# A change to a kernel

A Trainium2 kernel in raw Bass. Each change is traced through the code before it is run; then its result is given, and at the end why.

## The inputs

From the reference program:

~~~python
D_MODEL = 1024
BATCH = 1
SEQ = 256
DEPTH = 2
CHUNK = 64
N_MIXERS = 2
RMS_EPS = 1e-6
SWA_WINDOW = 128
SWA_CHUNKS = SWA_WINDOW // CHUNK
A_HEADS = 16
A_KV_HEADS = 4
A_GROUP = A_HEADS // A_KV_HEADS
A_HEAD_DIM = 64
A_Q_DIM = A_HEADS * A_HEAD_DIM
A_KV_DIM = A_KV_HEADS * A_HEAD_DIM
A_QKV_DIM = A_Q_DIM + 2 * A_KV_DIM
B_QK_HEADS = 8
B_V_HEADS = 16
B_HEAD_DIM = 128
B_QK_DIM = B_QK_HEADS * B_HEAD_DIM
B_V_DIM = B_V_HEADS * B_HEAD_DIM
B_CONV_DIM = 2 * B_QK_DIM + B_V_DIM
B_IN_DIM = B_CONV_DIM + B_V_DIM + 2 * B_V_HEADS
CONV_WIDTH = 4
D_FF_DENSE = 2816
N_EXPERTS = 8
TOP_K = 2
D_FF_EXPERT = 3584
kernel_name = 'hybrid_swa_sink_gdn_moe_trunk'
_drawn_inputs = setup_inputs
def setup_inputs(seed: int = 0) -> dict:
    key = jax.random.key(seed)
    ks = jax.random.split(key, 24)
    n_a = (DEPTH + 1) // 2
    n_b = DEPTH // 2
    f32 = jnp.float32
    def w(k, shape, fan_in):
        return jax.random.normal(k, shape, f32) * (fan_in ** -0.5)
    dt = jnp.exp(jax.random.uniform(ks[9], (n_b, B_V_HEADS), f32, np.log(1e-3), np.log(1e-1)))
    return {
        'x': jax.random.normal(ks[0], (BATCH, SEQ, D_MODEL), f32),
        'norm_g': 1.0 + 0.02 * jax.random.normal(ks[1], (DEPTH, 2, D_MODEL), f32),
        'final_norm_g': 1.0 + 0.02 * jax.random.normal(ks[2], (D_MODEL,), f32),
        'attn_w_qkv': w(ks[3], (n_a, D_MODEL, A_QKV_DIM), D_MODEL),
        'attn_b_qkv': 0.02 * jax.random.normal(ks[4], (n_a, A_QKV_DIM), f32),
        'attn_sinks': 0.5 * jax.random.normal(ks[5], (n_a, A_HEADS), f32),
        'attn_w_o': w(ks[6], (n_a, A_Q_DIM, D_MODEL), A_Q_DIM),
        'dn_w_in': w(ks[7], (n_b, D_MODEL, B_IN_DIM), D_MODEL),
        'dn_conv_w': w(ks[8], (n_b, CONV_WIDTH, B_CONV_DIM), CONV_WIDTH),
        'dn_a_log': jnp.log(jax.random.uniform(ks[10], (n_b, B_V_HEADS), f32, 1.0, 16.0)),
        'dn_dt_bias': dt + jnp.log(-jnp.expm1(-dt)),
        'dn_norm_g': 1.0 + 0.02 * jax.random.normal(ks[11], (n_b, B_HEAD_DIM), f32),
        'dn_w_o': w(ks[12], (n_b, B_V_DIM, D_MODEL), B_V_DIM),
        'ffn_w_gate': w(ks[13], (n_a, D_MODEL, D_FF_DENSE), D_MODEL),
        'ffn_w_up': w(ks[14], (n_a, D_MODEL, D_FF_DENSE), D_MODEL),
        'ffn_w_down': w(ks[15], (n_a, D_FF_DENSE, D_MODEL), D_FF_DENSE),
        'moe_w_router': w(ks[16], (n_b, D_MODEL, N_EXPERTS), D_MODEL),
        'moe_w_gate': w(ks[17], (n_b, N_EXPERTS, D_MODEL, D_FF_EXPERT), D_MODEL),
        'moe_w_up': w(ks[18], (n_b, N_EXPERTS, D_MODEL, D_FF_EXPERT), D_MODEL),
        'moe_w_down': w(ks[19], (n_b, N_EXPERTS, D_FF_EXPERT, D_MODEL), D_FF_EXPERT),
    }
def setup_inputs(seed=0):
    import zlib
    import numpy as np
    out = dict(_drawn_inputs(seed))
    spreads = {}
    factors = {}
    for name, (base, spread) in spreads.items():
        noise = np.random.default_rng([zlib.crc32(name.encode()), seed]).standard_normal(out[name].shape)
        drawn = base * np.exp(spread * noise) if base else spread * noise
        out[name] = jnp.asarray(drawn.astype(out[name].dtype))
    for name, factor in factors.items():
        out[name] = (out[name] * factor).astype(out[name].dtype)
    return out
~~~

## The kernel

This version passes the check below. Parts that the changes do not touch are left out, as marked.

~~~python
from contextlib import ExitStack
import numpy as np
import concourse.bass as bass
from concourse import mybir
ALU = mybir.AluOpType
ACT = mybir.ActivationFunctionType
F32 = mybir.dt.float32
F32R = mybir.dt.float32r
I32 = mybir.dt.int32
U32 = mybir.dt.uint32
AX_X = mybir.AxisListType.X
P = 128
SEQ = 256
TB = SEQ // P
D = 1024
KT = D // P
EPS = 1e-6
CHUNK = 64
NCH = SEQ // CHUNK
HEADS, KV_HEADS, HD = 16, 4, 64
QKV = (HEADS + 2 * KV_HEADS) * HD
PAIRS = HEADS // 2
# ... lines 23 to 25 left out
VH = 16
GROUPS = 4
GH = VH // GROUPS
# ... lines 29 to 54 left out
def alibi():
# ... lines 56 to 58 left out
    first = a.copy()
    first[:, :, :CHUNK] = -BIG
    return np.ascontiguousarray(np.stack([first, a]).astype(np.float32).reshape(2, P, PAIRS * P))
def trunk(nc, x, norm_g, final_norm_g, w_qkv, b_qkv, sinks, w_o, w_in, conv_w, a_log, dt_bias, dn_norm_g,
# ... lines 63 to 65 left out
    bank = [b[:, :] for b in psum]
# ... lines 67 to 73 left out
    xhi = at("xhi", 2048, 96, F32R)
    xlo = at("xlo", 2048, 104, F32R)
# ... lines 76 to 78 left out
    S = at("S", GH * BH, 131.875)[:, :].rearrange("p (h d) -> p h d", h=GH)
# ... lines 80 to 82 left out
    qT = at("qT", HEADS * SEQ, W0 + 24)[0:HD, :].rearrange("p (n h q) -> p n h q", n=NCH, h=HEADS)
    kT = at("kT", KV_HEADS * (CHUNK + SEQ), W0 + 40)[0:HD, :].rearrange("p (h t) -> p h t", h=KV_HEADS)
# ... lines 85 to 98 left out
    onhi = at("onhi", 4 * SEQ, W0 + 20, F32R)
    onlo = at("onlo", 4 * SEQ, W0 + 24, F32R)
    prj_v = at("prj_v", TB * 512, W0 + 4)[:, :].rearrange("p (b d) -> p b d", b=TB)
    attnT, wT = eight("attnT", 28), eight("wT", 32)
    cvall = at("cvall", 8 * SEQ, W0 + 36)[:, :].rearrange("p (n f) -> p n f", n=8)
# ... lines 104 to 125 left out
    hTf = at("hTf", KT * SEQ, W0 + 34)[:, :].rearrange("p (k t) -> p k t", k=KT)
# ... lines 127 to 162 left out
    with ExitStack() as ctx:
        def sem(name):
            if name not in sems:
                sems[name] = ctx.enter_context(nc.semaphore(name))
            return sems[name]
        landed = [sem(f"panel_landed{n}") for n in range(RAW)]
        hi_ready, lo_ready, panel_used = sem("hi_ready"), sem("lo_ready"), sem("panel_used")
# ... lines 170 to 196 left out
        PROJ, WO = {}, {}
# ... lines 198 to 202 left out
                n0, half = 2 * QK_DIM + m // 4 * V_DIM + g * 512, m % 2
                panels.append((w_in[half * 512:half * 512 + 512, n0:n0 + 512].rearrange("(k p) n -> p k n", p=P), 4))
        def out_panel(g, h):
            WO[g, h] = len(panels)
            panels.append((dn_w_o[g * 512:g * 512 + 512, h * 512:h * 512 + 512].rearrange("(k p) n -> p k n", p=P), 4))
        for m in range(6):
            project_panel(0, m)
        LIST = []
        for g in range(GROUPS):
            LIST.append(len(panels))
# ... lines 213 to 220 stand in the diff
        EP = FFE // 256 * 3
        assert EP % RAW == 0 and EP % SPLIT == 0
        HEAD = 8
        B_MOE = P_MOE + HEAD
        G1, U1, D0, G2, U2, D1, G3, U3, D2, GN, UN, D3 = 0, 4, 8, 12, 16, 20, 24, 26, 28, 32, 36, 40
        D3_LAST = GN
        def slot(t, n, ring):
            return t[:, (n % ring) * PANEL:(n % ring + 1) * PANEL]
        class Split:
            def __init__(self, one):
                self.one, self.n = one, 0
            def upto(self, n):
                while self.n <= min(n, P_MOE - 1):
                    self.one(self.n, self.n)
                    self.n += 1
        def last_turn(engine):
# ... lines 237 to 245 stand in the diff
            tile = (2 * g + t) if t < 2 else (8 + 2 * g + t - 2) if t < 4 else (16 + 4 * g + t - 4)
            return convw_v[:, w, tile:tile + 1]
        def group_part(g):
            return oall[g % 2]
        def head_src(f):
            b_ = bank[f % 4][0:HD, :]
            return b_.rearrange("p (h t) -> p h t", h=2) if f < 2 else b_.rearrange("p (h n q) -> p h n q", h=2, n=NCH)
        def head_dst(f):
            if f < 2:
                return kT[:, 2 * f:2 * f + 2, CHUNK:]
# ... lines 256 to 258 left out
        def _(sp):
# ... lines 260 to 284 left out
            sp.wait_ge(sem("x_ready"), 2)
# ... lines 286 to 289 left out
            sp.wait_ge(sem("o_done"), TB * GROUPS)
# ... lines 291 to 340 left out
        def _(pool):
# ... lines 342 to 375 left out
            def off_diagonal(g, lv):
                o = off0 if lv % 2 else off1
                if lv >= 3:
                    pool.wait_ge(sem("P_psum"), (g * (LEVELS - 1) + lv - 2) * 2)
                m_ = tb_(f"level{lv}").unsqueeze(1).broadcast_to([P, 8, P])
                pool.tensor_tensor(o, A, m_, ALU.mult).then_inc(sem("off_ready"), 1)
            for g in range(GROUPS):
# ... lines 383 to 397 left out
                for lv in range(3, LEVELS):
                    off_diagonal(g, lv)
# ... lines 400 to 404 left out
                if g + 1 < GROUPS:
# ... lines 406 to 412 left out
        def _(act):
# ... lines 414 to 418 left out
            def hi(n, v):
# ... lines 420 to 422 left out
                act.copy(slot(whi, n, SPLIT), slot(raw, n, RAW)).then_inc(hi_ready, 1)
            hi_panels = Split(hi)
            def split_hi(norm):
                for j in range(4):
                    act.wait_ge(sem("hT_psum"), 4 * norm + j + 1)
                    for k in range(2 * j, 2 * j + 2):
                        i = act.activation(xhi[:, k * SEQ:(k + 1) * SEQ], bank[j][:, k % 2 * SEQ:(k % 2 + 1) * SEQ],
# ... lines 430 to 445 left out
            act.copy(vsh[HD:P, 0, :], qkv[0:HD, 0, QKV - 256:])
            act.copy(vsh[0:HD, 1, :], qkv[HD:P, 0, QKV - 256:])
            act.copy(vsh[HD:P, 1, :], qkv[0:HD, 1, QKV - 256:]).then_inc(sem("vsh_ready"), 1)
            hi_panels.upto(4)
            def heads_sb(f0, f1, step):
                for f in range(f0, f1, step):
                    act.wait_ge(sem("head_psum"), f + 1)
                    act.copy(head_dst(f), head_src(f)).then_inc(sem("head_sb"), 1)
# ... lines 454 to 466 left out
            def probs_T(n):
# ... lines 468 to 470 left out
                for h in range(2):
                    i = act.copy(pT[:, 4 * h:4 * h + 4, :], bank[h].rearrange("p (j c) -> p j c", j=4))
                i.then_inc(sem("pT_ready"), 1)
            def attended_hi(n):
                act.wait_ge(sem("oT_psum"), n + 1)
                o_ = bank[2 + n % 2].rearrange("p (j t) -> p j t", j=PAIRS)
                act.copy(xhi[:, :].rearrange("p (j t) -> p j t", j=PAIRS)[:, :, n * CHUNK:(n + 1) * CHUNK], o_)\
# ... lines 478 to 493 left out
            for c in range(FCH + 1):
                if c < FCH:
# ... lines 496 to 503 left out
                    act.copy(hhi[:, :], bank[2]).then_inc(sem("hhi_ready"), 1)
# ... lines 505 to 507 left out
            act.copy(hhi[:, 0:256], wba[:, :]).then_inc(sem("wba_hi"), 1)
# ... lines 509 to 511 left out
            act.copy(hid[0:2 * VH, 0:SEQ], bank[4][0:2 * VH, 0:SEQ]).then_inc(sem("baT_ready"), 1)
# ... lines 513 to 522 left out
            def gate_sums():
                act.wait_ge(sem("gsum_psum"), 1)
                act.activation(egc, bank[5][:, 0:32], ACT.Exp)
                act.copy(gc, bank[5][:, 0:32]).then_inc(sem("gate_act"), 1)
                act.wait_ge(sem("gate_dve"), 3)
                act.activation(etail, etail, ACT.Exp).then_inc(sem("gate_act"), 1)
            def four(n):
                return bank[n].rearrange("p (n f) -> p n f", n=4)
            def projected(g, part):
                act.wait_ge(panel_used, PROJ[g, 2 * part + 1] + 1)
                for b in range(TB):
                    i = act.activation((group_part(g), prj_v)[part][:, b, :], bank[6 + b], ACT.Copy, scale=rs[:, b:b + 1])
                i.then_inc(sem(("prj_qk_ready", "prj_v_ready")[part]), 1)
# ... lines 536 to 542 stand in the diff
                hi_panels.upto(P_IN + 2 * part + 4)
                if part == 1:
                    gate_sums()
            hi_panels.upto(LIST[0] + 1)
            for g in range(GROUPS):
                more = g + 1 < GROUPS
                def ahead(place):
                    hi_panels.upto(LIST[g] + AHEAD[g][place] - 1)
                for t in range(8):
                    if t % 4 == 0:
                        act.wait_ge(sem("ch_psum"), 2 * g + t // 4 + 1)
                    act.activation(cvall[:, t, :], conv_src(t), ACT.Copy, scale=tap(g, t, 3)).then_inc(sem("tap_ready"), 1)
                act.wait_ge(sem("z_scaled"), g + 1)
# ... lines 556 to 567 left out
                for b in range(TB):
                    i = act.copy(qk[:, 4 * b:4 * b + 4, :], four(4 + b))
# ... lines 570 to 578 left out
                for b in range(TB):
                    i = act.copy(qkT[:, 4 * b:4 * b + 4, :], four(b))
                i.then_inc(sem("qkT_ready"), 1)
                act.wait_ge(sem("qdT_psum"), g + 1)
                for b in range(TB):
                    i = act.copy(qdecT[:, 4 * b:4 * b + 4, :], four(4 + b))
                i.then_inc(sem("qdT_ready"), 1)
                ahead(2)
                for lv in range(1, LEVELS):
                    u = g * (LEVELS - 1) + lv - 1
                    for b in range(TB):
                        act.wait_ge(sem("P_psum"), 2 * u + b + 1)
                        act.copy(Pm[:, 4 * b:4 * b + 4, :], four(2 + b)).then_inc(sem("P_ready"), 1)
                    if lv < LEVELS - 1:
                        v_ = g * (LEVELS - 2) + lv - 1
                        for b in range(TB):
                            act.wait_ge(sem("T_psum"), 2 * v_ + b + 1)
                            act.copy(T[:, 4 * b:4 * b + 4, :], four(b)).then_inc(sem("T_ready"), 1)
                    if more and lv == 1:
                        projected(g + 1, 1)
                    ahead(2 + lv)
                act.wait_ge(sem("wT_psum"), g + 1)
                for b in range(TB):
                    i = act.copy(wT[:, 4 * b:4 * b + 4, :], four(4 + b))
                i.then_inc(sem("wT_ready"), 1)
                for b in range(TB):
                    act.wait_ge(sem("v_psum"), g * TB + b + 1)
                    act.copy(vnew, bank[2].rearrange("p (h d) -> p h d", h=GH)).then_inc(sem("v_ready"), 1)
# ... lines 607 to 613 left out
            outputs_hi(GROUPS - 1)
            hi_panels.upto(P_MOE - 1)
            for j in range(4):
                act.wait_ge(sem("hT_psum"), 13 + j)
                act.copy(hTf[:, 2 * j:2 * j + 2, :], bank[j].rearrange("p (k t) -> p k t", k=2)).then_inc(sem("hTf_ready"), 1)
            for b in range(TB):
                act.wait_ge(sem("h2_ready"), b + 1)
                act.copy(h2hi[:, b, :], H3[:, b, :]).then_inc(sem("h2hi_ready"), 1)
            def ehi(n, done):
                act.wait_ge(landed[n % RAW], done * (16 * EP // RAW) + 16 * (n // RAW + 1))
                act.wait_ge(panel_used, done * EP + (n - SPLIT + 1))
                act.copy(slot(whi, n, SPLIT), slot(raw, n, RAW)).then_inc(hi_ready, 1)
# ... lines 626 to 630 left out
            def hidden_hi(u, wide_):
                act.wait_ge(sem("ehT_psum"), u + 1)
                for h in range(2 if wide_ else 1):
                    i = act.copy(ehhi[:, h * 512:(h + 1) * 512], bank[6 + h])
                i.then_inc(sem("ehhi_ready"), 1)
            def picked_rows(done):
                for h in range(2):
                    act.wait_ge(sem("pick_psum"), done + (h + 1))
                    act.copy(picked[:, h * 512:(h + 1) * 512], bank[6 + h]).then_inc(sem("picked_ready"), 1)
            def gathered_hi(done):
                for h in range(2):
                    act.wait_ge(sem("gath_psum"), done + (h + 1))
                    act.copy(xhi[:, h * 512:(h + 1) * 512], bank[6 + h]).then_inc(sem("gxhi_ready"), 1)
            def output_hi(used):
                act.wait_ge(panel_used, used)
                for h in range(2):
                    i = act.copy(yhi[:, h * 512:(h + 1) * 512], bank[4 + h])
                i.then_inc(sem("yhi_ready"), 1)
            def body(it, last):
# ... lines 650 to 662 left out
                act.copy(selT[:, :], bank[6][:, 0:256]).then_inc(sem("selT_ready"), 1)
# ... lines 664 to 702 left out
        def _(dve):
# ... lines 704 to 708 left out
            def lo(n, v):
                dve.wait_ge(hi_ready, v + 1)
                dve.tensor_tensor(slot(wlo, n, SPLIT), slot(raw, n, RAW), slot(whi, n, SPLIT).bitcast(F32),
                                  ALU.subtract).then_inc(lo_ready, 1)
            lo_panels = Split(lo)
            def norm(n, g_, h_):
# ... lines 715 to 719 left out
                dve.wait_ge(sem("rs_ready"), n + 1 + 3 * GROUPS)
# ... lines 721 to 724 left out
            def split_lo(norm):
                for j in range(4):
                    dve.wait_ge(sem("xhi_ready"), 4 * norm + j + 1)
                    for k in range(2 * j, 2 * j + 2):
                        s_ = slice(k * SEQ, (k + 1) * SEQ)
                        i = dve.scalar_tensor_tensor(out=xlo[:, s_], in0=bank[j][:, k % 2 * SEQ:(k % 2 + 1) * SEQ],
                                                     scalar=gcol[:, norm * KT + k:norm * KT + k + 1],
                                                     in1=xhi[:, s_].bitcast(F32), op0=ALU.mult, op1=ALU.subtract)
                    i.then_inc(sem("xlo_ready"), 1)
            def add_y(used, nth):
                for h in range(2):
# ... lines 736 to 739 left out
                    i.then_inc(sem("x_ready"), 1)
# ... lines 741 to 749 left out
            for c in range(3):
# ... lines 751 to 754 left out
                for b in range(TB):
                    s_ = slice(QKV_COLS[c], QKV_COLS[c] + 512)
# ... lines 757 to 768 left out
            def largest(n):
# ... lines 770 to 779 left out
                dve.tensor_tensor(es[n], sink8, mx[n], ALU.subtract).then_inc(sem("max_ready"), 1)
# ... lines 781 to 792 left out
            def attended_lo(n):
                dve.wait_ge(sem("oThi_ready"), n + 1)
                x3 = xlo[:, :].rearrange("p (j t) -> p j t", j=PAIRS)[:, :, n * CHUNK:(n + 1) * CHUNK]
                h3 = xhi[:, :].bitcast(F32).rearrange("p (j t) -> p j t", j=PAIRS)[:, :, n * CHUNK:(n + 1) * CHUNK]
                dve.tensor_tensor(x3, bank[2 + n % 2].rearrange("p (j t) -> p j t", j=PAIRS), h3, ALU.subtract)\
# ... lines 798 to 814 left out
            for c in range(FCH + 1):
                if c < FCH:
# ... lines 817 to 819 left out
                    for b in range(TB):
                        s_ = slice(b * 256, b * 256 + 256)
# ... lines 822 to 826 left out
                    dve.tensor_tensor(hlo[:, :], bank[2], hhi[:, :].bitcast(F32), ALU.subtract)\
# ... lines 828 to 832 left out
            dve.tensor_tensor(hlo[:, 0:256], wba[:, :], hhi[:, 0:256].bitcast(F32), ALU.subtract).then_inc(sem("wba_lo"), 1)
# ... lines 834 to 836 left out
            for b in range(TB):
                i = dve.tensor_scalar(ba[:, b * 32:(b + 1) * 32], bank[4][:, SEQ + b * 32:SEQ + (b + 1) * 32], rs[:, b:b + 1], None, ALU.mult)
# ... lines 839 to 856 left out
            dve.tensor_tensor(etail, bank[5][:, 32:64], gc, ALU.subtract).then_inc(sem("gate_dve"), 1)
# ... lines 858 to 860 left out
            dve.wait_ge(loads, 48)
            w3 = wr.rearrange("p (k e) -> p k e", k=KT)
            dve.tensor_tensor(w3, w3, gcol[:, 3 * KT:4 * KT].unsqueeze(2).broadcast_to([P, KT, NE]), ALU.mult)
            dve.memset(ranks[:, :], 0.0).then_inc(sem("router_ready"), 1)
            def z_scaled(g):
                dve.wait_ge(panel_used, PROJ[g, 5] + 1)
                dve.wait_ge(sem("ch_psum"), 2 * g + 1)
                for b in range(TB):
                    i = dve.tensor_scalar(group_part(g)[:, b, :], bank[6 + b], rs[:, b:b + 1], None, ALU.mult)
                i.then_inc(sem("z_scaled"), 1)
            def outputs_lo(g):
# ... lines 872 to 878 stand in the diff
                    s_ = X[:, b, h * 512:(h + 1) * 512]
                    i = dve.tensor_tensor(s_, s_, bank[first_bank(b, h)], ALU.add)
                return i
            def conv_taps(g, half):
                for w in (2, 1, 0):
                    s_ = 3 - w
                    for t in range(4 * half, 4 * half + 4):
                        if w == 2:
                            dve.wait_ge(sem("tap_ready"), 8 * g + t // 2 * 2 + 2)
                        i = dve.scalar_tensor_tensor(out=cvall[:, t, s_:], in0=conv_src(t)[:, 0:SEQ - s_],
                                                     scalar=tap(g, t, w), in1=cvall[:, t, s_:], op0=ALU.mult, op1=ALU.add)
                    if w:
                        link(i)
                i.then_inc(sem("conv_ready"), 1)
            lo_panels.upto(LIST[0] + 1)
            z_scaled(0)
            for g in range(GROUPS):
                def ahead(place):
                    lo_panels.upto(LIST[g] + AHEAD[g][place] - 1)
                conv_taps(g, 0)
                if g:
                    outputs_lo(g - 1)
# ... lines 901 to 906 stand in the diff
                for b in range(TB):
                    col = gc[:, b * VH + g * GH:b * VH + g * GH + GH].unsqueeze(2).broadcast_to([P, GH, P])
                    i = dve.tensor_tensor(E[:, 4 * b:4 * b + 4, :], bank[b].rearrange("p (n f) -> p n f", n=4), col, ALU.subtract)
                link(i)
                i = dve.scalar_tensor_tensor(out=E, in0=E, scalar=-1.0, in1=E, op0=ALU.mult, op1=ALU.min)
                i.then_inc(sem("dec_ready"), 1)
                dve.wait_ge(sem("qk_ready"), g + 1)
                dve.wait_ge(sem("rs_ready"), 3 + 3 * g + 1)
                r3 = r8.rearrange("p (b n) -> p b n", b=TB)
                link(dve.tensor_scalar(r3[:, :, 0:2], r3[:, :, 0:2], BH ** -0.5, None, ALU.mult))
                dve.tensor_tensor(qk, qk, r8.unsqueeze(2).broadcast_to([P, 8, P]), ALU.mult).then_inc(sem("qkn_ready"), 1)
                dve.wait_ge(sem("back_psum"), 2 * g + 2)
                for b in range(TB):
                    be = beta[:, b * VH + g * GH:b * VH + g * GH + GH].unsqueeze(2).broadcast_to([P, GH, P])
# ... lines 921 to 928 stand in the diff
                def shared(b, m):
                    kk = bank[2 + b].rearrange("p (k m f) -> p k m f", k=2, m=2)[:, :, m, :]
                    return kk.unsqueeze(2).broadcast_to([P, 2, 2, P])
                def by_pairs(t, b):
                    return t[:, 4 * b:4 * b + 4, :].rearrange("p (k r) f -> p k r f", r=2)
                for b in range(TB):
                    i = dve.tensor_tensor(by_pairs(A, b), shared(b, 1), by_pairs(EB, b), ALU.mult)
                i.then_inc(sem("A_ready"), 1)
                dve.wait_ge(sem("A_ready"), g + 1)
                level0 = tb_("level0").unsqueeze(1).broadcast_to([P, GH, P])
                eye = ident.unsqueeze(1).broadcast_to([P, GH, P])
# ... lines 940 to 947 left out
                for b in range(TB):
                    dve.wait_ge(sem("TT0_psum"), 2 * g + b + 1)
                    dve.tensor_tensor(TT[:, 4 * b:4 * b + 4, :], eye, bank[b].rearrange("p (n f) -> p n f", n=4), ALU.subtract)\
                        .then_inc(sem("TT0_ready"), 1)
                for b in range(TB):
                    t_ = T[:, 4 * b:4 * b + 4, :]
                    dve.tensor_tensor(t_, eye, t_, ALU.subtract).then_inc(sem("T1_ready"), 1)
                ahead(2)
                for lv in range(1, LEVELS):
                    u = g * (LEVELS - 1) + lv - 1
                    for b in range(TB):
                        dve.wait_ge(sem("dTT_psum"), 2 * u + b + 1)
                        t_ = TT[:, 4 * b:4 * b + 4, :]
                        if lv == 1:
# ... lines 962 to 969 stand in the diff
                        dve.wait_ge(sem("s_psum"), g + 1)
                        dve.tensor_copy(S, bank[3].rearrange("p (h d) -> p h d", h=GH)).then_inc(sem("S_ready"), 1)
                    elif g + 1 < GROUPS:
                        z_scaled(g + 1)
                    dve.wait_ge(sem("rs_ready"), 3 + 3 * g + 2 + b)
                    o3 = otmp[b][:, :].rearrange("p (h d) -> p h d", h=GH)
                    link(dve.tensor_tensor(o3, bank[b].rearrange("p (h d) -> p h d", h=GH),
                                           r8[:, 4 * b:4 * b + 4].unsqueeze(2).broadcast_to([P, GH, BH]), ALU.mult))
                    z_ = group_part(g)[:, b, :]
                    dve.wait_ge(sem("zg_ready"), g + 1)
                    dve.tensor_tensor(z_, z_, otmp[b][:, :], ALU.mult).then_inc(sem("o_done"), 1)
                    if b == 0:
# ... lines 982 to 989 stand in the diff
            i.then_inc(sem("ms_ready"), 1)
            dve.memset(selT[:, :].bitcast(F32), 0.0).then_inc(sem("selT_ready"), 1)
            for h in range(2):
                i = dve.memset(bank[4 + h], 0.0)
            i.then_inc(sem("zeroed"), 1)
            dve.wait_ge(gain_loaded, 16)
            dve.wait_ge(sem("rs_ready"), 4 + 3 * GROUPS)
            for b in range(TB):
                dve.scalar_tensor_tensor(out=H3[:, b, :], in0=X[:, b, :], scalar=rs[:, b:b + 1], in1=gain3[:, :],
                                         op0=ALU.mult, op1=ALU.mult).then_inc(sem("h2_ready"), 1)
            for b in range(TB):
                dve.wait_ge(sem("h2hi_ready"), b + 1)
                i = dve.tensor_tensor(h2lo[:, b, :], H3[:, b, :], h2hi[:, b, :].bitcast(F32), ALU.subtract)
            i.then_inc(sem("h2lo_ready"), 1)
            def elo(n, done):
                dve.wait_ge(hi_ready, done * EP + (n + 1))
                dve.tensor_tensor(slot(wlo, n, SPLIT), slot(raw, n, RAW), slot(whi, n, SPLIT).bitcast(F32),
                                  ALU.subtract).then_inc(lo_ready, 1)
            def hidden(u, used, wide_):
                dve.wait_ge(sem("esil_ready"), u + 1)
                dve.wait_ge(panel_used, used)
                for h in range(2 if wide_ else 1):
                    s_ = slice(h * 512, (h + 1) * 512)
                    i = dve.tensor_tensor(ehid[:, s_], bank[2 + h], esil[:, s_], ALU.mult)
                i.then_inc(sem("ehid_ready"), 1)
            def hidden_lo(u, wide_):
                dve.wait_ge(sem("ehhi_ready"), u + 1)
                for h in range(2 if wide_ else 1):
                    s_ = slice(h * 512, (h + 1) * 512)
                    i = dve.tensor_tensor(ehlo[:, s_], bank[6 + h], ehhi[:, s_].bitcast(F32), ALU.subtract)
# ... lines 1020 to 1024 left out
            def gathered_lo(done):
                for h in range(2):
                    dve.wait_ge(sem("gxhi_ready"), done + (h + 1))
                    s_ = slice(h * 512, (h + 1) * 512)
                    dve.tensor_tensor(xlo[:, s_], bank[6 + h], xhi[:, s_].bitcast(F32), ALU.subtract)\
                        .then_inc(sem("gxlo_ready"), 1)
            def output_lo(it):
                dve.wait_ge(sem("yhi_ready"), it + 1)
                for h in range(2):
                    s_ = slice(h * 512, (h + 1) * 512)
                    i = dve.tensor_tensor(ylo[:, s_], bank[4 + h], yhi[:, s_].bitcast(F32), ALU.subtract)
# ... lines 1036 to 1106 left out
            link(dve.tensor_tensor(e2[:, 0:2], t3[:, :, 1], t3[:, :, 0], ALU.subtract))
# ... lines 1108 to 1126 left out
            for b in range(TB):
                s_ = slice(b * NE, (b + 1) * NE)
                i = dve.tensor_scalar(cmb[:, b, 1:NE + 1], oh1[:, s_], gt[:, b:b + 1], None, ALU.mult)
            link(i)
            for b in range(TB):
                s_ = slice(b * NE, (b + 1) * NE)
# ... lines 1133 to 1151 left out
        def _(pe):
            def triple(ps, lhs_hi, lhs_lo, n, cols, start, stop):
                wh, wl = slot(whi, n, SPLIT)[:, cols], slot(wlo, n, SPLIT)[:, cols]
                pe.matmul(ps, lhs_hi, wh, start=start, stop=False)
                pe.matmul(ps, lhs_hi, wl, start=False, stop=False)
                return pe.matmul(ps, lhs_lo, wh, start=False, stop=stop)
            def xT(k, b):
                s_ = slice(k * SEQ + b * P, k * SEQ + (b + 1) * P)
                return xhi[:, s_], xlo[:, s_]
            def use(n):
                pe.wait_ge(lo_ready, n + 1)
            def wide_panel(n, half, outs):
                use(n)
                for b in range(TB):
                    for k in range(4):
# ... lines 1167 to 1169 left out
                        i = triple(outs[b], *xT(kt, b), n, slice(k * 512, (k + 1) * 512), kt == 0, kt == KT - 1)
                i.then_inc(panel_used, 1)
                return n + 1
            def narrow_panel(n, outs, norm=None):
                use(n)
                for b in range(TB):
                    for k in range(KT):
                        if norm is not None and b == 0 and k % 2 == 0:
                            pe.wait_ge(sem("xlo_ready"), 4 * norm + k // 2 + 1)
                        i = triple(outs[b], *xT(k, b), n, slice(k * 256, (k + 1) * 256), k == 0, k == KT - 1)
                i.then_inc(panel_used, 1)
                return n + 1
            def row_half(n, b, lhs, first, last):
                use(n)
                for k in range(2):
                    for h in range(2):
                        i = triple(bank[4 + 2 * b + h], *lhs(k, b), n, slice(k * 1024 + h * 512, k * 1024 + (h + 1) * 512),
                                   first and k == 0, last and k == 1)
                return i
            def last_rows(n, lhs):
                use(n)
                for h in range(2):
                    for b in range(TB):
                        for k in range(2):
                            i = triple(bank[4 + 2 * b + h], *lhs(k, b), n, slice(k * 1024 + h * 512, k * 1024 + (h + 1) * 512),
# ... lines 1195 to 1202 left out
            def transposed(h_, norm):
                for j in range(4):
                    if norm == 0:
                        pe.wait_ge(x_late if j >= 2 else x_loaded, 16)
                    else:
                        pe.wait_ge(sem("x_ready"), 2 * (norm - 1) + j // 2 + 1)
                    for kk in range(2):
                        for b in range(TB):
                            k = 2 * j + kk
                            i = pe.transpose(bank[j][:, kk * SEQ + b * P:kk * SEQ + (b + 1) * P],
                                             h_[:, b, k * P:(k + 1) * P], ident)
                    i.then_inc(sem("hT_psum"), 1)
            def keep_clock(count, o_):
                for _ in range(count):
                    pe.matmul(o_, spare[:, 0:P], spare[:, :], start=True, stop=True)
            pe.wait_ge(sem("spare_ready"), 1)
            keep_clock(10, bank[7])
# ... lines 1220 to 1224 left out
            keep_clock(14, bank[7])
            def heads_T(f0, f1):
                for f in range(f0, f1):
                    if f >= 4:
                        pe.wait_ge(sem("head_sb"), f - 3)
                    for m in range(2):
                        col = (HEADS + 2 * f + m) * HD if f < 2 else (2 * f - 4 + m) * HD
                        for b in range(TB):
                            i = pe.transpose(bank[f % 4][0:HD, m * SEQ + b * P:m * SEQ + (b + 1) * P],
# ... lines 1234 to 1245 left out
            def scores(n_, j0, j1):
                if n_ >= 2:
                    pe.wait_ge(sem("score_sb"), n_ - 1)
                for j in range(j0, j1):
                    o_ = bank[6 - 2 * (n_ % 2) + j // 4][:, j % 4 * P:(j % 4 + 1) * P]
                    i = pe.matmul(o_, qT[:, n_, 2 * j:2 * j + 2, :].rearrange("p h q -> p (h q)"),
# ... lines 1252 to 1298 left out
            def hT(k, b):
                s_ = slice(k * SEQ + b * P, k * SEQ + (b + 1) * P)
                return hhi[:, s_], hlo[:, s_]
            for c in range(FCH + 1):
# ... lines 1303 to 1308 left out
                if c < FCH:
                    pe.wait_ge(sem("hid_ready"), c + 1)
                    for k in range(2):
                        for b in range(TB):
                            i = pe.transpose(bank[2][:, k * SEQ + b * P:k * SEQ + (b + 1) * P],
# ... lines 1314 to 1316 left out
            def beta_decay():
                pe.wait_ge(sem("xlo_ready"), 12)
                pe.wait_ge(sem("wba_lo"), 1)
                o_ = bank[4][0:2 * VH, 0:SEQ]
                for k in range(KT):
                    s_, x_ = slice(k * 2 * VH, (k + 1) * 2 * VH), slice(k * SEQ, (k + 1) * SEQ)
                    pe.matmul(o_, hhi[:, s_], xhi[:, x_], start=k == 0, stop=False)
                    pe.matmul(o_, hlo[:, s_], xhi[:, x_], start=False, stop=False)
                    i = pe.matmul(o_, hhi[:, s_], xlo[:, x_], start=False, stop=k == KT - 1)
                i.then_inc(sem("baT_psum"), 1)
            def beta_decay_T():
                pe.wait_ge(sem("baT_ready"), 1)
                for b in range(TB):
                    i = pe.transpose(bank[4][:, SEQ + b * 2 * VH:SEQ + (b + 1) * 2 * VH], hid[0:2 * VH, b * P:(b + 1) * P],
                                     ident[0:2 * VH, 0:2 * VH])
                i.then_inc(sem("ba_psum"), 1)
            def gate_sums():
                pe.wait_ge(sem("gate_dve"), 2)
                pe.wait_ge(tab_loaded, 16)
                for m, name in enumerate(("tri", "ones")):
                    i = pe.matmul(bank[5][:, m * 32:(m + 1) * 32], tb_(name), g32, start=True, stop=True)
                i.then_inc(sem("gsum_psum"), 1)
            def project(g, i):
                m, b = divmod(i, 2)
                nn = PROJ[g, m]
# ... lines 1342 to 1348 stand in the diff
                if b == 0:
                    use(nn)
                if m < 2:
                    for k in range(KT):
                        if g == 0 and i == 0 and k % 2 == 0:
                            pe.wait_ge(sem("xlo_ready"), 8 + k // 2 + 1)
                        i_ = triple(bank[6 + b][:, m * 256:(m + 1) * 256], *xT(k, b), nn, slice(k * 256, (k + 1) * 256),
                                    k == 0, k == KT - 1)
                else:
                    for k in range(4):
                        kt = m % 2 * 4 + k
                        i_ = triple(bank[6 + b], *xT(kt, b), nn, slice(k * 512, (k + 1) * 512), kt == 0, kt == KT - 1)
                if b == 1:
                    i_.then_inc(panel_used, 1)
            def output(g, i, o_):
                h, b = divmod(i, 2)
                nn = WO[g, h]
                if b == 0:
# ... lines 1367 to 1385 stand in the diff
            def outputs_T(g):
                pe.wait_ge(sem("o_done"), TB * (g + 1))
                for f in range(2):
                    for kk in range(2):
                        for b in range(TB):
                            i = pe.transpose(bank[f][:, kk * SEQ + b * P:kk * SEQ + (b + 1) * P],
                                             group_part(g)[:, b, (2 * f + kk) * P:(2 * f + kk + 1) * P], ident)
                    i.then_inc(sem("on_psum"), 1)
            for i in range(12):
                if i == 4:
                    keep_clock(15, bank[0])
                project(0, i)
                if i == 1:
                    beta_decay()
                if i == 2:
                    beta_decay_T()
                if i == 7:
                    gate_sums()
            pe.wait_ge(sem("gate_act"), 4)
            for g in range(GROUPS):
                done = [0]
                def filling(place):
                    for k in range(done[0], FILLED[g][place]):
# ... lines 1409 to 1415 stand in the diff
                            project(g + 1, k if k < 4 else k - 2 if k < 10 else k - 4)
                    done[0] = max(done[0], FILLED[g][place])
                for half in range(2):
                    pe.wait_ge(sem(("prj_qk_ready", "prj_v_ready")[half]), g + 1)
                    for t in range(4 * half, 4 * half + 4):
                        src = (group_part(g), prj_v)[half]
                        for b in range(TB):
                            i = pe.transpose(conv_src(t)[:, b * P:(b + 1) * P], src[:, b, t % 4 * P:(t % 4 + 1) * P], ident)
                    i.then_inc(sem("ch_psum"), 1)
# ... lines 1425 to 1436 stand in the diff
                        i = pe.transpose(bank[4 + b][:, t * P:(t + 1) * P], cvall[:, t, b * P:(b + 1) * P], ident)
                i.then_inc(sem("back_psum"), 1)
                filling(2)
                pe.wait_ge(sem("gm_ready"), g + 1)
                if g:
                    pe.wait_ge(sem("onlo_ready"), 2 * g)
                for b in range(TB):
                    i = pe.matmul(bank[b], tb_("ones"), gm[:, 4 * b:4 * b + 4, :], start=True, stop=True)
                i.then_inc(sem("R_psum"), 1)
                pe.wait_ge(sem("convs_ready"), 2 * g + 2)
                for t in range(4):
# ... lines 1448 to 1479 left out
                for lv in range(1, LEVELS):
                    u = g * (LEVELS - 1) + lv - 1
                    o = off0 if lv % 2 else off1
                    pe.wait_ge(sem("off_ready"), u + 1)
                    for b in range(TB):
                        if lv == 1:
# ... lines 1486 to 1492 left out
                    filling(6 + lv)
                    for b in range(TB):
                        pe.wait_ge(sem("P_ready"), 2 * u + b + 1)
                        if lv > 1:
                            pe.wait_ge(sem("T_ready"), 2 * (g * (LEVELS - 2) + lv - 2) + b + 1)
# ... lines 1498 to 1503 left out
                    if lv < LEVELS - 1:
# ... lines 1505 to 1516 left out
                for b in range(TB):
                    pe.wait_ge(*((sem("S_ready"), g + 1) if b else (sem("wT_ready"), g + 1)))
                    for h in range(GH):
                        o_ = bank[2][:, h * P:(h + 1) * P]
                        m = 4 * b + h
                        i = pe.matmul(o_, TT[:, m, :], vb[:, m, :], start=True, stop=b == 0)
                        if b:
                            i = pe.matmul(o_, wT[:, m, :], S[:, h, :], start=False, stop=True)
                    i.then_inc(sem("v_psum"), 1)
                    pe.wait_ge(sem("v_ready"), g * TB + b + 1)
                    if b == 0:
                        for h in range(GH):
                            i = pe.matmul(bank[3][:, h * P:(h + 1) * P], ktail[:, h, :], vnew[:, h, :], start=True, stop=True)
                        i.then_inc(sem("s_psum"), 1)
                    for h in range(GH):
                        o_ = bank[b][:, h * P:(h + 1) * P]
                        m = 4 * b + h
                        i = pe.matmul(o_, attnT[:, m, :], vnew[:, h, :], start=True, stop=b == 0)
# ... lines 1535 to 1547 stand in the diff
                if k % 2 == 0:
                    pe.wait_ge(sem("hTf_ready"), k // 2 + 1)
                for b in range(TB):
                    i = pe.matmul(bank[6 + b][:, 0:NE], hTf[:, k, b * P:(b + 1) * P], wr[:, k * NE:(k + 1) * NE],
                                  start=k == 0, stop=k == KT - 1)
            i.then_inc(sem("logit_psum"), 1)
            keep_clock(28, bank[1])
            pe.wait_ge(sem("masks_ready"), 1)
            pe.matmul(bank[0][:, 0:3 * NE], tb_("tri"), own, start=True, stop=False)
            pe.matmul(bank[0][:, 0:3 * NE], tb_("ones"), earlier, start=False, stop=True).then_inc(sem("rank_psum"), 1)
            keep_clock(5, bank[1])
            pe.wait_ge(sem("h2lo_ready"), 1)
            def gxT(k):
                return xhi[:, k * P:(k + 1) * P], xlo[:, k * P:(k + 1) * P]
            def gate_up(n0, done, first, end):
                for j in range(first, end):
# ... lines 1564 to 1566 left out
                    for k in range(2):
                        kt = 2 * i + k
                        for h in range(2):
                            at_ = k * 1024 + h * 512
                            last = triple(bank[2 * m + h], *gxT(kt), n, slice(at_, at_ + 512), kt == 0, kt == KT - 1)
                    last.then_inc(panel_used, 1)
            def gate_up_half(n0, done, first, end):
                for j in range(first, end):
# ... lines 1575 to 1577 left out
                    for k in range(4):
                        kt = 4 * i + k
                        last = triple(bank[2 * m], *gxT(kt), n, slice(k * 512, (k + 1) * 512), kt == 0, kt == KT - 1)
                    last.then_inc(panel_used, 1)
            def down(n0, done, u, m0, m1, first, last):
                pe.wait_ge(sem("ehlo_ready"), u + 1)
                for m in range(m0, m1):
                    n = n0 + m
                    pe.wait_ge(lo_ready, done * EP + (n + 1))
                    for k in range(2):
                        s_ = slice((2 * m + k) * P, (2 * m + k + 1) * P)
                        for h in range(2):
                            i = triple(bank[4 + h], ehhi[:, s_], ehlo[:, s_], n, slice(k * 1024 + h * 512, k * 1024 + (h + 1) * 512),
# ... lines 1591 to 1597 left out
            def pick(tokens):
                pe.wait_ge(sem("sel_ready"), tokens + 1)
                for h in range(2):
                    s_ = slice(h * 512, (h + 1) * 512)
# ... lines 1602 to 1605 left out
            def gather(done):
                for h in range(2):
                    pe.wait_ge(sem("picked_ready"), done + (h + 1))
                    for k in range(4):
                        d_ = slice((4 * h + k) * P, (4 * h + k + 1) * P)
                        i = pe.transpose(bank[6 + h][:, k * P:(k + 1) * P], picked[:, d_], ident)
                    i.then_inc(sem("gath_psum"), 1)
            def scatter(k):
                b, h = divmod(k, 2)
                s_, t_ = slice(h * 512, (h + 1) * 512), selT[:, b * P:(b + 1) * P]
# ... lines 1616 to 1657 left out
            keep_clock(4, bank[1])
            gather(0)
            keep_clock(6, bank[1])
# ... lines 1661 to 1678 left out
def kernel(**inputs):
# ... lines 1680 to 1691 left out
    args.append(nc.dram_tensor("out_0_dram", (1, SEQ, D), F32, kind="ExternalOutput").ap())
# ... lines 1693 to 1695 left out
~~~

## The check

Each version is built for the chip and then run in the instruction-level simulator with its race detector on. The run must end, and the outputs must be finite and agree with the reference within bounds. A version can fail by a data race, a semaphore race, a deadlock, NaN or inf, wrong values, a read of memory that it has not written, or a refusal by the build. The simulator fills memory that was never written with NaN and refuses most reads of bytes that still belong to an earlier tile.

## Change 1, to the kernel above

~~~diff
--- before.py
+++ after.py
@@ -213,8 +213,10 @@
             for m in range(6):
                 if g + 1 < GROUPS:
                     project_panel(g + 1, m)
-                if g and m in (1, 3):
-                    out_panel(g - 1, m // 2)
+                if g == 1 and m in (1, 3):
+                    out_panel(0, m // 2)
+                if g == GROUPS - 1 and m < 4:
+                    out_panel(1 + m // 2, m % 2)
         for h in range(2):
             out_panel(GROUPS - 1, h)
         P_MOE = len(panels)
@@ -237,9 +239,11 @@
             again = engine.value_load(npass[0:1, 0:1], min_val=0, max_val=1)
             return again * NE + (NE - 1)
         FILLED = ((2, 3, 4, 5, 6, 7, 7, 8, 9, 10, 11, 12, 12, 12), (2, 3, 4, 5, 6, 8, 9, 10, 11, 12, 13, 14, 15, 16),
-                  (2, 3, 4, 5, 6, 8, 9, 10, 11, 12, 13, 14, 15, 16), (0, 0, 1, 2, 3, 4, 4, 4, 4, 4, 4, 4, 4, 4))
-        AHEAD = ((4, 5, 6, 6, 7, 7, 8, 8, 9, 9), (4, 5, 6, 7, 8, 8, 9, 9, 10, 11), (4, 5, 6, 7, 8, 8, 9, 9, 10, 11),
-                 (3, 3, 4, 4, 4, 4, 4, 4, 4, 4))
+                  (2, 3, 4, 5, 6, 7, 7, 8, 9, 10, 11, 12, 12, 12), (2, 2, 3, 4, 5, 6, 6, 6, 6, 6, 6, 6, 6, 6))
+        AHEAD = ((4, 5, 6, 6, 7, 7, 8, 8, 9, 9), (4, 5, 6, 7, 8, 8, 9, 9, 10, 11), (4, 5, 6, 6, 7, 7, 8, 8, 9, 9),
+                 (4, 4, 5, 5, 6, 6, 6, 6, 6, 6))
+        def gated(g):
+            return (xhi[:, 0:4 * SEQ], xlo[:, 0:4 * SEQ]) if g == GROUPS - 2 else (onhi[:, :], onlo[:, :])
         def conv_src(t):
             return bank[(4, 5, 2, 3)[t // 2]][:, t % 2 * SEQ:(t % 2 + 1) * SEQ]
         def tap(g, t, w):
@@ -536,7 +540,7 @@
             def outputs_hi(g):
                 for f in range(2):
                     act.wait_ge(sem("on_psum"), 2 * g + f + 1)
-                    act.copy(onhi[:, f * 512:(f + 1) * 512], bank[f]).then_inc(sem("onhi_ready"), 1)
+                    act.copy(gated(g)[0][:, f * 512:(f + 1) * 512], bank[f]).then_inc(sem("onhi_ready"), 1)
             for part in range(2):
                 hi_panels.upto(P_IN + 2 * part + 3)
                 projected(0, part)
@@ -872,7 +876,8 @@
                 for f in range(2):
                     dve.wait_ge(sem("onhi_ready"), 2 * g + f + 1)
                     s_ = slice(f * 512, (f + 1) * 512)
-                    dve.tensor_tensor(onlo[:, s_], bank[f], onhi[:, s_].bitcast(F32), ALU.subtract).then_inc(sem("onlo_ready"), 1)
+                    hi_, lo_ = gated(g)
+                    dve.tensor_tensor(lo_[:, s_], bank[f], hi_[:, s_].bitcast(F32), ALU.subtract).then_inc(sem("onlo_ready"), 1)
             def add_outputs(g, h, first_bank):
                 dve.wait_ge(panel_used, WO[g, h] + 1)
                 for b in range(TB):
@@ -901,6 +906,8 @@
                 else:
                     lo_panels.upto(LIST[0] + 2)
                 conv_taps(g, 1)
+                if g == GROUPS - 1:
+                    add_outputs(1, 0, lambda b, h: 6 + b).then_inc(sem("outputs_added"), 1)
                 dve.wait_ge(sem("qk_squares"), g + 1)
                 dve.tensor_reduce(ss8, qkT, AX_X, ALU.add).then_inc(sem("qk_sums"), 1)
                 dve.wait_ge(sem("R_psum"), g + 1)
@@ -921,8 +928,10 @@
                     i = dve.tensor_tensor(vb[:, 4 * b:4 * b + 4, :], bank[2 + b].rearrange("p (n f) -> p n f", n=4), be, ALU.mult)
                 i.then_inc(sem("vb_ready"), 1)
                 ahead(0)
-                if g:
-                    add_outputs(g - 1, 0, lambda b, h: 6 + b).then_inc(sem("outputs_added"), 1)
+                if g == 1:
+                    add_outputs(0, 0, lambda b, h: 6 + b).then_inc(sem("outputs_added"), 1)
+                if g == GROUPS - 1:
+                    add_outputs(1, 1, lambda b, h: 6 + b).then_inc(sem("outputs_added"), 1)
                 ahead(1)
                 dve.wait_ge(sem("EB_ready"), g + 1)
                 dve.wait_ge(sem("kk_psum"), g + 1)
@@ -962,8 +971,10 @@
                             dve.wait_ge(sem("TT0_ready"), 2 * g + b + 1)
                         dve.tensor_tensor(t_, t_, bank[4 + b].rearrange("p (n f) -> p n f", n=4), ALU.subtract)\
                             .then_inc(sem("TT_ready"), 1)
-                    if g and lv == 3:
-                        add_outputs(g - 1, 1, lambda b, h: 6 + b).then_inc(sem("outputs_added"), 1)
+                    if g == 1 and lv == 3:
+                        add_outputs(0, 1, lambda b, h: 6 + b).then_inc(sem("outputs_added"), 1)
+                    if g == GROUPS - 1 and lv == 1:
+                        add_outputs(2, 0, lambda b, h: 6 + b).then_inc(sem("outputs_added"), 1)
                     ahead(2 + lv)
                 for b in range(TB):
                     if b == 0:
@@ -982,8 +993,10 @@
                         ahead(9)
             outputs_lo(GROUPS - 1)
             lo_panels.upto(P_MOE - 1)
+            add_outputs(GROUPS - 2, 1, lambda b, h: 6 + b).then_inc(sem("outputs_added"), 1)
+            dve.wait_ge(sem("outputs_added"), 2 * (GROUPS - 1))
             for h in range(2):
-                add_outputs(GROUPS - 1, h, lambda b, h: 4 + 2 * b + h).then_inc(sem("x_ready"), 1)
+                add_outputs(GROUPS - 1, h, lambda b, h: 2 + 2 * b + h).then_inc(sem("x_ready"), 1)
             dve.wait_ge(sem("x_ready"), 6)
             for b in range(TB):
                 i = dve.tensor_tensor_reduce(H3[:, b, :], X[:, b, :], X[:, b, :], 1.0, 0.0, ALU.mult, ALU.add, ms[:, b:b + 1])
@@ -1342,7 +1355,7 @@
                 if i == 0 and g:
                     pe.wait_ge(sem("z_scaled"), g)
                 if i in (4, 8):
-                    if g < 2:
+                    if g != 2:
                         pe.wait_ge(sem(("prj_qk_ready", "prj_v_ready")[i // 4 - 1]), g + 1)
                     else:
                         pe.wait_ge(sem("outputs_added"), 2 * (g - 2) + i // 4)
@@ -1367,19 +1380,21 @@
                     use(nn)
                 for k in range(4):
                     s_ = slice(k * SEQ + b * P, k * SEQ + (b + 1) * P)
-                    i_ = triple(o_, onhi[:, s_], onlo[:, s_], nn, slice(k * 512, (k + 1) * 512), k == 0, k == 3)
+                    i_ = triple(o_, gated(g)[0][:, s_], gated(g)[1][:, s_], nn, slice(k * 512, (k + 1) * 512), k == 0, k == 3)
                 if b == 1:
                     i_.then_inc(panel_used, 1)
             def output_between(g, i):
                 if i == 0:
                     pe.wait_ge(sem("onlo_ready"), 2 * g + 2)
-                    if g + 2 < GROUPS:
-                        pe.wait_ge(sem("prj_qk_ready"), g + 3)
+                    if g == 0:
+                        pe.wait_ge(sem("prj_qk_ready"), 3)
+                    elif g == 1:
+                        pe.wait_ge(sem("z_scaled"), GROUPS)
                     else:
-                        pe.wait_ge(sem("z_scaled"), g + 2)
+                        pe.wait_ge(sem("outputs_added"), 4)
                 if i == 2:
-                    if g + 2 < GROUPS:
-                        pe.wait_ge(sem("prj_v_ready"), g + 3)
+                    if g == 0:
+                        pe.wait_ge(sem("prj_v_ready"), 3)
                     else:
                         pe.wait_ge(sem("outputs_added"), 2 * g + 1)
                 output(g, i, bank[6 + i % 2])
@@ -1409,7 +1424,9 @@
                         if g == 0:
                             project(1, k)
                         elif g == GROUPS - 1:
-                            output_between(g - 1, k)
+                            output_between(1 + k // 4, k % 4)
+                        elif g == 2:
+                            project(3, k)
                         elif k in (4, 5, 10, 11):
                             output_between(g - 1, k - 4 if k < 6 else k - 8)
                         else:
@@ -1425,12 +1442,9 @@
                 filling(0)
                 if g == GROUPS - 1:
                     pe.wait_ge(sem("z_scaled"), GROUPS)
-                    keep_clock(5, bank[6])
                 if g:
                     outputs_T(g - 1)
                 filling(1)
-                if g == GROUPS - 1:
-                    keep_clock(14, bank[6])
                 pe.wait_ge(sem("convs_ready"), 2 * g + 1)
                 for t in range(4):
                     for b in range(TB):
@@ -1535,13 +1549,14 @@
                         if b:
                             i = pe.matmul(o_, qdecT[:, m, :], S[:, h, :], start=False, stop=True)
                     i.then_inc(sem("o_psum"), 1)
-            pe.wait_ge(sem("outputs_added"), 2 * (GROUPS - 1))
-            keep_clock(14, bank[6])
+            output_between(GROUPS - 2, 2)
             outputs_T(GROUPS - 1)
-            keep_clock(4, bank[6])
+            output_between(GROUPS - 2, 3)
             pe.wait_ge(sem("onlo_ready"), 2 * GROUPS)
+            pe.wait_ge(sem("S_ready"), GROUPS)
+            pe.wait_ge(sem("v_ready"), TB * GROUPS)
             for i in range(4):
-                output(GROUPS - 1, i, bank[4 + 2 * (i % 2) + i // 2])
+                output(GROUPS - 1, i, bank[2 + 2 * (i % 2) + i // 2])
             transposed(X, 3)
             pe.wait_ge(sem("router_ready"), 1)
             for k in range(KT):
~~~

### Trace

1. Inventory, in diff order.
 - Panel list: WO[1,*] and WO[2,*] all move to g=3.
 - FILLED and AHEAD rows 2 and 3 change. New `gated(g)` gives the low 1024 columns of xhi/xlo for g=2, and onhi/onlo otherwise.
 - `outputs_hi`, `outputs_lo` and `output` use `gated`.
 - DVE: adds for (1,0), (1,1) and (2,0) at three places in g=3; (2,1) after the loop, then a wait `outputs_added` ≥ 6; final adds use banks 2+2b+h.
 - PE `project` gate becomes `g != 2`; `output_between` gets new waits; `filling` gets new dispatch.
 - keep_clock calls are removed. The tail becomes output_between(2,2), outputs_T(3), output_between(2,3), then three waits, then outputs into banks 2 to 5.

2. Panel order against use order. Let L = LIST[3]. The g=1 list is unchanged, g=2 has six projections, and g=3 has WO10=L, WO11=L+1, WO20=L+2, WO21=L+3. WO30=L+4 and WO31=L+5 follow, so P_MOE is unchanged. PE in g=2 runs `project(3,k)` for k=0..11. In g=3, `output_between(1 + k // 4, k % 4)` for k=0..5 gives (1,0..3),(2,0),(2,1), and the tail gives (2,2),(2,3), then group 3. Consumption matches the list, so `panel_used` thresholds mean the intended panels.

3. Count of `outputs_added`: add(0,0)→1, add(0,1)→2, add(1,0)→3, add(1,1)→4, add(2,0)→5, add(2,1)→6. The waits are project(2,4)≥1, project(2,8)≥2, (1,2)≥3, (2,0)≥4, (2,2)≥5, and the DVE wait ≥6. Each asks for exactly the preceding reader of banks 6 and 7. Only DVE increments it, in order.

4. Does `project(3,·)` keep banks 6 and 7 safe? i=0 waits `z_scaled` 3, the read of group 2's z. i=4 waits `prj_qk_ready` 4 and i=8 waits `prj_v_ready` 4. No output lies between them in g=2 any more, so those are the right readers. FILLED[2] equals FILLED[0], with k=7 at place 7 (lv 1) and k=8 at place 8. ACT calls `projected(g + 1, 1)` at lv 1, ahead of lv 2. No cycle.

5. Does projected(3,0) overwrite oall[1] while outputs_T(1) reads it? It waits for PROJ[3,1] used, which is k=3 at filling(2), and outputs_T(1) precedes filling(1) on PE. The Trainium skill's tensor-engine page states that matmuls start and complete in program order, so the transposes are over.

6. xhi/xlo as group 2's operand. Last readers are project(3,11) on PE in g=2. ACT writes xhi after `on_psum` 5 and 6, raised by later transposes on the same PE queue. DVE writes xlo after `onhi_ready`. Both are ordered behind those reads. Dtype is F32R as onhi is, and columns 0:1024 fit in 2048; `bitcast` on such slices appears elsewhere. PE reads only after `onlo_ready` 6 in output_between(2,0).

7. onhi/onlo hold group 1 until k=3 of g=3. Group 2 no longer writes them. Group 3's write waits `on_psum` 7, behind output(1,3) on PE. Whether some left-out tile aliases W0+20..28 late in a group cannot be seen; the printed prj_v at +4 and attnT at +28 do not overlap.

8. Start of g=3 on PE. filling(0) runs k=0,1 and waits `onlo_ready` 4 (done in g=2) and `z_scaled` 4. DVE z_scaled(3) in g=2's tail needs ch_psum 7, and both ch_psum halves come before filling(0). It also needs PROJ[3,5], used by place 11. WO10 is split already, since AHEAD[2] ends at 9, three panels past six. No cycle.

9. Splitting capacity. SPLIT is left out, but 42 % SPLIT is 0, and unchanged AHEAD[0] ends at 9 while only 6 panels of that group are consumed, so SPLIT is at least 3. Take 3.
 - Place 0 asks 4 panels, needing 1 consumed: k=1 at filling(0).
 - Place 2 asks 5, needing 2: k=3 at filling(3).
 - Place 4 asks 6, needing 3: k=5 at filling(5), before the levels.
 So WO21, WO30 and WO31 are split before the tail. This also answers whether output_between(2,2), standing before outputs_T(3), could wait for a lo split that DVE does only after outputs_lo(3): no, WO21 came at ahead(0).

10. Cycles in g=3.
 - k=2 at filling(2) waits 3, from DVE after conv_taps(3,1); that chain needs outputs_T(2) and ch_psum 8, both earlier on PE.
 - add(1,1) needs k=3 at filling(3); the former version's add(2,0) stood at this DVE point and needed filling(3) too.
 - k=4 at filling(4) waits 4 from that point; formerly PE waited at filling(4) for the same point.
 - add(2,0) at lv 1 needs k=5 at filling(5), before lv 1.
 The placement of fillings 3 to 5 is left out, but the dependencies coincide with earlier ones.

11. Read-after-write on X within DVE. The Trainium skill's vector-engine page warns that the drain does not order a same-engine read after a write.
 - add(1,0) waits WO10 used, and PE had waited `outputs_added` 2.
 - add(1,1) follows a PE wait of 3.
 - add(2,0) follows a PE wait of 4, covering add(1,0).
 - add(2,1) follows a wait of 5, covering add(1,1).
 - Group 3's adds have no such PE wait for 6, and the new `dve.wait_ge(sem("outputs_added"), 2 * (GROUPS - 1))` supplies it.

12. Tail banks. outputs_T(3) writes banks 0 and 1 after `o_done` 8. output_between(2,2) and (2,3) write 6 and 7 after wait 5. Final outputs i=0..3 write banks 2,4,3,5, and DVE reads 2+2b+h: h=0 gives 2,4 and h=1 gives 3,5. Matched.
 - Bank 2's last reader is vnew: `v_ready` 8 is waited.
 - Bank 3's is the S copy: `S_ready` 4 is waited.
 - Banks 4 and 5 were read for wT, and `wT_ready` 4 was waited before the v loop.
 Correct addends follow.

13. After that, transposed(X,3) writes banks 0,1 after x_ready 5, with `onlo_ready` 8 already waited, and banks 2,3 after x_ready 6, behind both final adds. Logits go to banks 6,7; add(2,1) precedes x_ready 5 through the DVE wait on 6. The memset of banks 4,5 follows the DVE wait on x_ready 6. The PSUM page's bank-collision hazard is closed for each pair.

14. Removed keep_clock calls carried no increment, and the old PE wait on 6 guarded bank 6 for keep_clock, now gone. `z_scaled` ≥ 4 remains before outputs_T(2). Additions to X keep the order group 0,1,2,3 per half, so values are unchanged.

15. Weighing: the riskiest new access is the final matmuls into banks 2 and 3, closed by the `v_ready` 8 and `S_ready` 4 waits; next is xhi's reuse, closed by `on_psum` behind project(3,11). The residual doubt is aliasing in left-out allocation lines. The forecast is a pass.

Verdict before the run: it passes the check (chance of passing: 86 in 100).

### Result

The version passed the check. It also gave the right result on a Trainium2 chip.

## Why change 1 passed

A near version failed with a data race:

~~~text
RaceCondition: Single-core race (core 0)
READ(X_54) without proper synchronization with prior op WRITE(X_54) which is DVE instruction #474, but this READ is only synchronized with DVE instructions through #473.
Prior Instruction I-3258 : DVE TensorTensor wait:S[panel_used]>=73 out=[dt.float32@X_54_set+512:[[2048, 128], [1, 512]]] in=[dt.float32@X_54_set+512:[[2048, 128], [1, 512]], dt.float32@bank6_set:[[512, 128], [1, 512]]] op=AluOpType.add 
Current Instruction I-3264 : DVE TensorTensor wait:S[panel_used]>=75 out=[dt.float32@X_54_set+512:[[2048, 128], [1, 512]]] in=[dt.float32@X_54_set+512:[[2048, 128], [1, 512]], dt.float32@bank3_set:[[512, 128], [1, 512]]] op=AluOpType.add 
~~~

From that version to this one:

~~~diff
--- before.py
+++ after.py
@@ -994,5 +994,6 @@
             outputs_lo(GROUPS - 1)
             lo_panels.upto(P_MOE - 1)
-            add_outputs(GROUPS - 2, 1, lambda b, h: 6 + b)
+            add_outputs(GROUPS - 2, 1, lambda b, h: 6 + b).then_inc(sem("outputs_added"), 1)
+            dve.wait_ge(sem("outputs_added"), 2 * (GROUPS - 1))
             for h in range(2):
                 add_outputs(GROUPS - 1, h, lambda b, h: 2 + 2 * b + h).then_inc(sem("x_ready"), 1)
~~~

The easiest place to break is the second half of `X` on the vector queue. `add_outputs(GROUPS - 2, 1, ...)` now stands right before group 3's adds, and `add_outputs(GROUPS - 1, 1, ...)` reads the columns it wrote. The adds of groups 1 and 2 are covered through PE: each follows an `outputs_added` wait of `project` or `output_between`, then `panel_used`. After the last add of group 2 no PE wait for 6 remains. The added `.then_inc(sem("outputs_added"), 1)` with `dve.wait_ge(sem("outputs_added"), 2 * (GROUPS - 1))` closes it: that add is the sixth increment.

The near version lacks both. Its message names the add from `bank6` into `X_54_set+512` under `panel_used` 73 and the add from `bank3` into the same columns under 75. These are b = 0, h = 1 of groups 2 and 3, since WO[2,1] and WO[3,1] lie two panels apart. The reader is "only synchronized with DVE instructions through #473"; the writer is #474. The rule comes from the message and the vector-engine page: queue order does not make a same-engine read after a write safe. Harm from the near version on a chip was not run.

Banks 2 and 3 are closed by the waits for `v_ready` 8 and `S_ready` 4. PE already makes both at g = 3, b = 1 of the group loop, so the two new lines repeat them.

The trace in hindsight. The forecast was right. Step 11 decided it: it walked the adds of groups 1 to 3 into `X` and found that only group 3's adds lack a PE wait for 6, "and the new `dve.wait_ge(...)` supplies it". The near version's message confirms this for h = 1; at h = 0 the PE wait for 5 already covers the previous write. Step 12 closed the moved banks with the right waits, but it places the `wT_ready` 4 wait before the v loop, where the printed code makes it inside that loop at b = 0.

Step 1 is false in "WO[1,*] and WO[2,*] all move to g=3": the old `out_panel(g - 1, m // 2)` already listed group 2's panels at g = 3, so only WO[1,*] moves there. The order in step 2 is still right.

Step 14 says too little of the old PE wait on 6: it guarded not only bank 6 for `keep_clock` but also banks 6 and 7 for the old final outputs, and through `panel_used` it ordered group 3's adds into `X` behind group 2's last add.

Step 7 left open aliasing over onhi and onlo, step 9 inferred SPLIT from AHEAD, and steps 9 and 10 leaned on filling calls that are left out; the pass settles these doubts for this version.

To carry over. When accumulating adds are moved next to each other on the vector queue, list for each the wait that covers the previous write of the same columns. Where the waits on another engine used to carry that order, check that one still stands between the last two adds.
